# Transformer forward pass with two attention layers and two recurrent mixers

A Trainium2 kernel in Tile, and a series of changes to it. Each change is traced through the code, then its result is given.

The host code unrolls every projection into weight chunks, and the main loop walks their pieces: `weights` supplies a hi and a lo copy of the weights, `ck.mm` issues the matmuls, `others()` advances every active generator by one step, and the piece's post evacuates a finished PSUM bank. Activations are likewise kept as hi and lo halves in `XH`/`XL` and `OH`/`OL`, and each product sums three matmuls. PSUM is divided into two "w" banks, two "s" banks and four "d" banks. Tile inserts the semaphores, and `manual_schedule` is entered at the top, so correctness rests on the order in which the Python code emits writers and readers. `drain`, the `pre` hooks, `hold` and `deferred` make that order fit the tasks and their slots.

## The inputs

The reference program's inputs, by name, type and shape:

~~~text
x: float32 [1, 256, 1024]
positions: int32 [1, 256]
attn_norm: float32 [2, 1024]
w_qkv_a: float32 [1, 1024, 3072]
w_o_a: float32 [1, 1024, 1024]
kv_norm: float32 [1024]
w_kv_b: float32 [1024, 512]
w_q_b: float32 [1, 1024, 1024]
sinks_b: float32 [1, 16]
w_o_b: float32 [1, 1024, 1024]
ffn_norm: float32 [2, 1024]
w_up: float32 [2, 1024, 5632]
conv_w: float32 [2, 3, 5632]
conv_b: float32 [2, 5632]
w_down: float32 [2, 2816, 1024]
final_norm: float32 [1024]
norm_mix_pre_2: float32 [1, 1024]
norm_mix_post_2: float32 [1, 1024]
norm_mlp_pre_2: float32 [1, 1024]
norm_mlp_post_2: float32 [1, 1024]
w_in_2: float32 [1, 1024, 14352]
conv_a_2: float32 [1, 4, 4096]
a_log_2: float32 [1, 8]
dt_bias_2: float32 [1, 8]
norm_a_2: float32 [1, 256]
norm_b_2: float32 [1, 2048]
w_br_a_2: float32 [1, 2048, 1024]
w_br_b_2: float32 [1, 2048, 1024]
w_out_2: float32 [1, 1024, 1024]
w_up_2: float32 [1, 1024, 4096]
w_down_2: float32 [1, 4096, 1024]
~~~

## The kernel

This version passes the check below. Parts that the changes do not touch are left out, as marked.

~~~python
from contextlib import ExitStack
import numpy as np
import concourse.bass as bass
import concourse.tile as tile
from concourse import mybir
from concourse._compat import with_exitstack
F32 = mybir.dt.float32
F32R = mybir.dt.float32r
BF = mybir.dt.bfloat16
I32 = mybir.dt.int32
U8 = mybir.dt.uint8
AF = mybir.ActivationFunctionType
OP = mybir.AluOpType
AX = mybir.AxisListType
T = 256
D = 1024
EPS = 1e-6
LEVELS = 7
LA = 3
QUIET = False
SY = 3
HB = 6
RAW = 4
MAGIC = 12582912.0
SWAP = list(range(8, 16)) + list(range(8)) + list(range(16, 32))
QB_HEADS = [(p, 4 + p) for p in range(4)] + [(8 + p, 12 + p) for p in range(4)]
PRM = [("g_attn0", 8), ("g_attn1", 8), ("g_kv", 8), ("g_ffn0", 8), ("g_ffn1", 8), ("g_fin", 8),
       ("g_mixpre", 8), ("g_mixpost", 8), ("g_mlppre", 8), ("g_mlppost", 8),
       ("cw0", 132), ("cw1", 132), ("cb0", 44), ("cb1", 44), ("conv_a", 128),
       ("norm_a", 2), ("norm_b", 16), ("a_log", 8), ("dt_bias", 8), ("sinks", 16),
       ("invf", 1), ("sgn", 1)]
CST = [("ident", 128), ("le", 128), ("gt", 128), ("decw", 4 * 256), ("cosb", 256), ("sinb", 256)]
def offsets(spec):
    out, o = {}, 0
    for n, w in spec:
        out[n] = (o, o + w)
        o += w
    return out, o
PRM_O, PRM_N = offsets(PRM)
CST_O, CST_N = offsets(CST)
@with_exitstack
def body(ctx: ExitStack, tc: tile.TileContext, a, stop=None):
    nc = tc.nc
    V, S, PE, G = nc.vector, nc.scalar, nc.tensor, nc.gpsimd
    ctx.enter_context(tc.manual_schedule())
    one = ctx.enter_context(tc.tile_pool(name="one", bufs=1))
    wk = ctx.enter_context(tc.tile_pool(name="wk", bufs=2))
    ps = ctx.enter_context(tc.tile_pool(name="ps", bufs=1, space=bass.MemoryType.PSUM))
    def T1(shape, dt=F32, name=None):
        return one.tile(shape, dt, name=name)
    def TW(shape, tag, bufs=2, dt=F32):
        return wk.tile(shape, dt, name=tag, tag=tag, bufs=bufs)
    side = {"n": 0, "dbusy": False}
    def PT(tag="side"):
        if tag == "side":
            n = side["n"] = (side["n"] + 1) % 6
            tag = "s" if side["dbusy"] or n < 2 else "d"
        return ps.tile([128, 512], F32, name="ps_" + tag, tag=tag, bufs={"w": 2, "s": 2, "d": 4}[tag])
    xT = T1([128, 8, T], name="xT")
    XH, XL = T1([128, 8, T], F32R, "XH"), T1([128, 8, T], F32R, "XL")
    OH, OL = T1([128, 16, T], F32R, "OH"), T1([128, 16, T], F32R, "OL")
    REG = T1([128, 4096], name="REG")
    prm, cst = T1([128, PRM_N], name="prm"), T1([128, CST_N], name="cst")
    lvl = T1([128, LEVELS, 2, 128], U8, "lvl")
    def P_(n, i=None):
        lo, hi = PRM_O[n]
        return prm[:, lo:hi] if i is None else prm[:, lo + i:lo + i + 1]
    def C_(n):
        lo, hi = CST_O[n]
        return cst[:, lo:hi]
    nc.scalar.dma_start(prm, a["prm"])
    for b in range(4):
        nc.sync.dma_start(xT[:, 2 * b:2 * b + 2], a["x"][:, 2 * b:2 * b + 2])
    posi = TW([128, T], "e", 2, I32)
    nc.scalar.dma_start(posi, a["pos"])
    nc.scalar.dma_start(cst, a["cst"])
    lvli = REG[:, 0:LEVELS * 256].bitcast(I32)
    nc.scalar.dma_start(lvli, a["lvl"])
    ident = C_("ident")
    ones = T1([128, 1], name="ones")
    V.memset(ones, 1.0)
    mhalf = T1([128, 16], name="mhalf")
    V.memset(mhalf, -0.5)
    def bc(ap, n):
        return ap[:, None, :].to_broadcast([128, n, ap.shape[1]])
    def v2(t):
        return t.rearrange("p (a b) -> p a b", a=2)
    def mm(out, lhsT, rhs, start, stop):
        PE.matmul(out, lhsT, rhs, start=start, stop=stop, skip_group_check=True)
    def tr(out, in_):
        PE.transpose(out, in_, ident)
# ... lines 92 to 97 left out
    class Chunk:
        def __init__(self, src, cols, npieces, mm, pre=None, post=None):
            self.src, self.cols, self.np, self.mm = src, cols, npieces, mm
            self.pre, self.post = pre, post or {}
            self.bank = None
            self.join = self.quiet = False
    def add(ck):
        ck.i = len(chunks)
        chunks.append(ck)
        return ck
    def order():
        i = 0
        while i < len(chunks):
            g = chunks[i:i + 2] if chunks[i].join else chunks[i:i + 1]
            i += len(g)
            for s in range(g[0].np):
                pieces.extend((ck, s) for ck in g)
        seen = set()
        for ck, s in pieces:
            if (ck.i, s // 2) not in seen:
                seen.add((ck.i, s // 2))
                halves.append((ck, s // 2 * 2))
        where.update({(ck.i, s): n for n, (ck, s) in enumerate(halves)})
        last_of.extend([0] * len(halves))
        for i, (ck, s) in enumerate(pieces):
            last_of[where[ck.i, s // 2 * 2]] = i
    def emit_dma(n):
        ck, s = halves[n]
        w = ck.cols // ck.np * min(2, ck.np)
        raws[n] = TW([128, 1024], "raw", RAW)
        c = s * ck.cols // ck.np
        nc.sync.dma_start(raws[n][:, :w], ck.src[:, c:c + w])
    def emit_hi(n):
        ck, s = halves[n]
        w = ck.cols // ck.np * min(2, ck.np)
        hi = TW([128, 1024], "hi", LA + 1, F32R)
        S.activation(hi[:, :w], raws[n][:, :w], AF.Copy)
        parts[n] = [hi, w]
    def emit_lo(n):
        hi, w = parts[n]
        lo = TW([128, 1024], "lo", LA + 1, F32R)
        V.tensor_tensor(lo[:, :w], raws.pop(n)[:, :w], hi[:, :w].bitcast(F32), op=OP.subtract)
        parts[n] = (hi, lo)
    def ahead(i):
        while state["dma"] < len(halves) and state["dma"] < state["lo"] + RAW:
            emit_dma(state["dma"])
            state["dma"] += 1
        if state["lo"] < state["hi"]:
            emit_lo(state["lo"])
            state["lo"] += 1
        elif state["hi"] < len(halves) and (state["hi"] < LA + 1 or last_of[state["hi"] - LA - 1] < i):
            emit_hi(state["hi"])
            state["hi"] += 1
        else:
            return False
        return True
    def weights(i, ck, s):
        n = where[ck.i, s // 2 * 2]
        while state["lo"] <= n:
            assert ahead(i - 1)
        hi, lo = parts[n]
        w = ck.cols // ck.np
        c = slice(s % 2 * w, s % 2 * w + w)
        if last_of[n] == i:
            del parts[n]
        return hi[:, c], lo[:, c]
    active, running, used = [], [], {}
    def start(gen):
        active.append(gen)
        return gen
    def step(gen):
        running.append(gen)
        try:
            next(gen)
        except StopIteration:
            active.remove(gen)
        running.pop()
    def others():
        for g in list(active):
            if g in active and g not in running:
                step(g)
    def drain(gen):
        while gen in active:
            step(gen)
    RING = {"y": 2, "qk": 3, "qn": 2, "v": 4, "zg": 4, "DD": 3, "nLT": 3, "AT": 3, "z": 2}
    def hold(shape, tag):
        while used.get(tag, 0) >= RING[tag]:
            others()
        used[tag] = used.get(tag, 0) + 1
        if tag == "z":
            zn[0] += 1
            return REG[:, 3072 + 512 * (zn[0] % 2):3584 + 512 * (zn[0] % 2)].rearrange("p (a b) -> p a b", a=2)
        return TW(shape, tag, RING[tag])
    zn = [0]
    def free(*tags):
        for t in tags:
            used[t] -= 1
    def normed():
        drain(cur["stat"])
        drain(cur["renorm"])
    def wbank():
        if len(deferred) >= 4:
            drain(cur["stat"])
            late(1)
        if len(deferred) >= 2 and wn[0] % 4 in (2, 3):
            wn[0] += 1
            return PT("d")
        wn[0] += 1
        return PT("w")
    wn = [0]
    def waiting():
        return cur["stat"] in active or cur.get("renorm") in active
    def late(n=99):
        while deferred and n:
            deferred.pop(0)()
            n -= 1
    def wpost(post):
        def f(ck):
            if waiting():
                deferred.append(lambda: post(ck.bank))
            else:
                while deferred:
                    deferred.pop(0)()
                post(ck.bank)
        return f
    def drain_all():
        while active:
            others()
    def W_chunk(src, xs, post, pre=None):
        def m(ck, s, hi, lo):
            xh, xl = xs
            if s == 0:
                ck.bank = wbank()
            for kk in range(2):
                k = 2 * s + kk
                for f in range(2):
                    o = ck.bank[:, f * T:(f + 1) * T]
                    c = slice(kk * 256 + f * 128, kk * 256 + f * 128 + 128)
                    mm(o, hi[:, c], xh[:, k], k == 0 and f == 0, False)
                    mm(o, hi[:, c], xl[:, k], False, False)
                    mm(o, lo[:, c], xh[:, k], False, k == 7)
        return add(Chunk(src, 2048, 4, m, pre, {3: wpost(post)}))
    def X_chunk(src, xs, post, pre=None):
        def m(ck, s, hi, lo):
            xh, xl = xs
            if s == 0:
                ck.bank = wbank()
            for kk in range(2):
                k = 2 * s + kk
                for t in range(2):
                    o = ck.bank[:, t * T:(t + 1) * T]
                    c = slice(kk * T, kk * T + T)
                    tt = slice(t * 128, t * 128 + 128)
                    mm(o, xh[:, k, tt], hi[:, c], k == 0 and t == 0, False)
                    mm(o, xl[:, k, tt], hi[:, c], False, False)
                    mm(o, xh[:, k, tt], lo[:, c], False, k == 7)
        return add(Chunk(src, 2048, 4, m, pre, {3: wpost(post)}))
    def N_chunk(src, xs, n, post):
        def m(ck, s, hi, lo):
            xh, xl = xs
            ck.bank = wbank()
            o = ck.bank[:n, :T]
            for k in range(8):
                c = slice(k * n, k * n + n)
                mm(o, hi[:, c], xh[:, k], k == 0, False)
                mm(o, hi[:, c], xl[:, k], False, False)
                mm(o, lo[:, c], xh[:, k], False, k == 7)
        return add(Chunk(src, 8 * n, 1, m, None, {0: wpost(post)}))
    class DGroup:
        pass
    def D_chunk(grp, src, c, n, ops, post=None, pre=None, done=None, barrier=True):
        def m(ck, s, hi, lo):
            if c == 0:
                if s == 0:
                    grp.banks = [None] * 4
                    side["dbusy"] = True
                grp.banks[s] = PT("d")
            for f in range(2):
                o = grp.banks[s][:, f * T:(f + 1) * T]
                for kk in range(2):
                    xh, xl = ops(2 * c + kk)
                    w = slice(kk * 256 + f * 128, kk * 256 + f * 128 + 128)
                    last = c == n - 1 and kk == 1
                    mm(o, hi[:, w], xh, c == 0 and kk == 0 and f == 0, False)
                    mm(o, hi[:, w], xl, False, False)
                    mm(o, lo[:, w], xh, False, last)
        p = {}
        def dpost(s):
            if s == 3:
                side["dbusy"] = False
            post(s, grp.banks[s])
        if c == n - 1:
            for s in range(4):
                p[s] = (lambda s: lambda ck: dpost(s))(s)
        elif done is not None:
            p[3] = lambda ck: done(c)
        ck = add(Chunk(src, 2048, 4, m, pre, p))
        ck.quiet = QUIET and barrier and c == n - 1
        ck.join = barrier and c == n - 2
        return ck
    def slots(t):
        return OH[:, t % 16], OL[:, t % 16]
    def split_gain(k, g, hi, lo):
        S.activation(hi, xT[:, k], AF.Copy, scale=g)
        V.scalar_tensor_tensor(lo, xT[:, k], g, hi.bitcast(F32), op0=OP.mult, op1=OP.subtract)
    def split(src, hi, lo):
        S.activation(hi, src, AF.Copy)
        V.tensor_tensor(lo, src, hi.bitcast(F32), op=OP.subtract)
    class Norm:
        def __init__(self, tag="nacc"):
            self.acc, self.tag = None, tag
        def room(self, b):
            if b == 0:
                self.acc = TW([128, 512], self.tag, RING.get(self.tag, 1))
                return self.acc
            return TW([128, 512], "sq")
        def feed(self, b, sq):
            if b > 0:
                V.tensor_tensor(self.acc, self.acc, sq, op=OP.add)
            if b == 3:
                V.tensor_tensor(self.acc[:, :T], self.acc[:, :T], self.acc[:, T:], op=OP.add)
        def sums(self, out):
            for t in range(2):
                mm(out[:, t:t + 1], self.acc[:, t * 128:t * 128 + 128], ones, True, True)
    def square(src, sq=None):
        if sq is None:
            sq = TW([128, 512], "sq")
        S.activation(sq, src, AF.Square)
        return sq
    def rows(tok, n, bank):
        for t in range(n):
            tr(bank[:, t * 128:t * 128 + 128], tok[:, t:t + 1].to_broadcast([128, 128]))
    RB = T1([128, T], name="RB")
    RTOK = T1([128, 2], name="RTOK")
    def renorm():
        xn = {}
        def lo(b):
            V.tensor_tensor(XL[:, 2 * b:2 * b + 2], xn.pop(b), XH[:, 2 * b:2 * b + 2].bitcast(F32), op=OP.subtract)
            free("qn")
        for b in range(4):
            if b % 2 == 0:
                yield
            xn[b] = hold([128, 2, T], "qn")
            V.tensor_tensor(xn[b], TG[:, 2 * b:2 * b + 2], bc(RB, 2), op=OP.mult)
            S.activation(XH[:, 2 * b:2 * b + 2], xn[b], AF.Copy)
            if b > 0:
                lo(b - 1)
        lo(3)
    def sumsq(norm, c):
        norm.feed(c, square(xT[:, 2 * c:2 * c + 2], norm.room(c)))
    def stat(norm, g):
        for _ in range(SY):
            yield
        p = PT("s")
        norm.sums(p)
        m = TW([128, 2], "tok2", 4)
        V.tensor_scalar(m, p[:, :2], 1.0 / D, EPS, op0=OP.mult, op1=OP.add)
        G.tensor_tensor(RTOK, m, mhalf[:, :2], op=OP.pow)
        yield
        yield
        p = PT("s")
        rows(RTOK, 2, p)
        S.copy(RB, p[:, :T])
        if g:
            cur["renorm"] = start(renorm())
    cur = {}
    CT, ST = T1([128, T], name="CT"), T1([128, T], name="ST")
    CR, SR = T1([128, T], name="CR"), T1([128, T], name="SR")
    def angles():
        pf, ang, kq = TW([128, T], "e"), TW([128, T], "e"), TW([128, T], "u")
        V.tensor_copy(pf, posi)
        V.tensor_scalar(ang, pf, P_("invf"), None, op0=OP.mult)
        V.tensor_scalar(kq, ang, float(np.float32(0.15915494309189535)), MAGIC, op0=OP.mult, op1=OP.add)
        V.tensor_scalar(kq, kq, MAGIC, None, op0=OP.subtract)
        c1 = 6.28125
        c2 = float(np.float32(np.round((2 * np.pi - c1) * 2 ** 20) / 2 ** 20))
# ... lines 374 to 381 left out
        S.activation(ST, ang, AF.Sin)
        V.tensor_scalar(ST, ST, P_("sgn"), None, op0=OP.mult)
    def rope_rows():
        V.tensor_tensor(CR, CT, RB, op=OP.mult)
        V.tensor_tensor(SR, ST, RB, op=OP.mult)
    def rope(bank, out, C, S_):
        sw, t1 = TW([128, 512], "u"), TW([128, 512], "y")
        V.stream_shuffle(sw, bank, mask=SWAP)
        V.tensor_tensor(v2(t1), v2(bank), bc(C, 2), op=OP.mult)
        V.tensor_tensor(v2(sw), v2(sw), bc(S_, 2), op=OP.mult)
        V.tensor_tensor(out, v2(t1), v2(sw), op=OP.add)
    maskA, maskB, identb = T1([128, 128], BF, "maskA"), T1([128, 128], BF, "maskB"), T1([128, 128], BF, "identb")
    def masks2():
        t = TW([128, T], "e")
        V.tensor_tensor(t[:, :128], C_("le"), ident, op=OP.subtract)
        V.tensor_scalar(maskA, t[:, :128], -1e30, None, op0=OP.mult)
        V.tensor_tensor(t[:, 128:], C_("gt"), ident, op=OP.add)
        V.tensor_scalar(maskB, t[:, 128:], -1e30, None, op0=OP.mult)
        V.tensor_copy(identb, ident)
    def attend(q, k, v, slot, window=False, sink=None, delay=0, done=False):
# ... lines 402 to 428 left out
        for h in range(2):
            for qb, c in ((0, slice(0, 128)), (1, slice(128, 384))):
                i = 2 * h + qb
                S.activation(e[h][:, c], banks[h][:, c], AF.Exp, bias=nm[:, i:i + 1], scale=0.125,
                             accum_out=sums[:, i:i + 1])
        if sink is not None:
            es = TW([128, 4], "es", 4)
            for h in range(2):
                S.activation(es[:, 2 * h:2 * h + 2], nm[:, 2 * h:2 * h + 2], AF.Exp,
                             bias=P_("sinks", sink + h))
        yield
        if sink is not None:
# ... lines 441 to 443 left out
        for h in range(2):
            for qb, c in ((0, slice(0, 128)), (1, slice(128, 384))):
                i = 2 * h + qb
                V.tensor_scalar(e[h][:, c], e[h][:, c], ri[:, i:i + 1], None, op0=OP.mult)
        yield
        pT = [TW([128, 384], "h", HB) for _ in range(2)]
        for h in range(2):
            b = PT()
            for i in range(3):
                tr(b[:, i * 128:i * 128 + 128], e[h][:, i * 128:i * 128 + 128])
            S.copy(pT[h], b[:, :384])
        yield
        b = PT("s")
        for h in range(2):
            o = slice(64 * h, 64 * h + 64)
            mm(b[o, 0:256], v(0, h), pT[h][:, 0:256], True, False)
            mm(b[o, 128:256], v(1, h), pT[h][:, 256:384], False, True)
        yield
        split(b[:, :T], *slots(slot))
    VA = REG[:, 0:2048].rearrange("p (t c) -> p t c", t=2)
    xs0 = (XH, XL)
    xsR = (OH[:, 8:16], OL[:, 8:16])
    TG = REG[:, 2048:4096].rearrange("p (k t) -> p k t", k=8)
    def feed_x(b, g, xs, norm=None):
        s = slice(2 * b, 2 * b + 2)
        for k in (2 * b, 2 * b + 1):
            S.activation(TG[:, k], xT[:, k], AF.Copy, scale=g[:, k:k + 1])
        split(TG[:, s], xs[0][:, s], xs[1][:, s])
        if norm:
            sumsq(norm, b)
    def start_stat(norm, g=None):
        cur["stat"] = start(stat(norm, g))
    n0 = Norm()
    def v0_post(c):
        def f(bank):
            for t in range(2):
                S.activation(VA[:, t, c * 256:c * 256 + 256], bank[:, t * T:t * T + T], AF.Copy,
                             scale=RTOK[:, t:t + 1])
        return f
    att = {}
    def qk0_post(j):
        def f(bank):
            qk = hold([128, 2, T], "qk")
            rope(bank, qk, CT, ST)
            att[j] = start(attend(qk[:, 0], qk[:, 1],
                                  lambda t, h: VA[:, t, j * 128 + h * 64:j * 128 + h * 64 + 64],
                                  j, done=True))
        return f
    for c in range(4):
        X_chunk(a["wv0"][c], xsR, v0_post(c)).join = c == 0
    for j in range(8):
        W_chunk(a["wqk0"][j], xs0, qk0_post(j), normed if j == 0 else None)
    def resid(norm, s, bank, gains, targets, g=None):
        V.tensor_tensor(xT[:, 2 * s:2 * s + 2], xT[:, 2 * s:2 * s + 2], v2(bank), op=OP.add)
        feed_x(s, P_(gains[0]), targets[0], norm)
        if s == 3:
            start_stat(norm, gains[0] if g is None else g)
    def o_post(norm, gains, targets, g=None):
        return lambda s, bank: resid(norm, s, bank, gains, targets, g)
    def need(*js):
        def f():
            for j in js:
                while j not in att:
                    others()
                drain(att[j])
        return f
    g0 = DGroup()
    nf0 = Norm()
    for c in range(4):
        D_chunk(g0, a["wo0"][c], c, 4, slots, o_post(nf0, ["g_ffn0"], [xsR]),
                need(2 * c, 2 * c + 1))
    RAWCH = 3
    def evac(u, bank, raw):
        if raw:
            V.tensor_tensor(u, v2(bank), bc(RB, 2), op=OP.mult)
        else:
            S.copy(u, v2(bank))
    def ffn(l, dpost):
        cw, cb = "cw%d" % l, "cb%d" % l
        tasks = {}
        def act(j, bank):
            u = TW([128, 2, T], "u")
            y = hold([128, 2, T], "y")
            evac(u, bank, j < RAWCH)
            for i in range(2):
                t = j + 22 * i
                S.activation(y[:, i], u[:, i] if j < RAWCH else bank[:, i * T:i * T + T], AF.Identity, bias=P_(cb, t), scale=P_(cw, 3 * t + 2))
            yield
            for i in range(2):
                t = j + 22 * i
                V.scalar_tensor_tensor(y[:, i, 1:], u[:, i, :T - 1], P_(cw, 3 * t + 1), y[:, i, 1:],
                                       op0=OP.mult, op1=OP.add)
                V.scalar_tensor_tensor(y[:, i, 2:], u[:, i, :T - 2], P_(cw, 3 * t), y[:, i, 2:],
                                       op0=OP.mult, op1=OP.add)
            sg = TW([128, T], "e")
            S.activation(sg, y[:, 0], AF.Silu)
            yield
            V.tensor_tensor(sg, sg, y[:, 1], op=OP.mult)
            free("y")
            split(sg, *slots(j % 8))
        def post(j):
            def f(bank):
                tasks[j] = start(act(j, bank))
                step(tasks[j])
            return f
        def pre(c):
            def f():
                drain(tasks[2 * c])
                drain(tasks[2 * c + 1])
            return f
        grp = DGroup()
        def dchunk(c):
            D_chunk(grp, a["wd%d" % l][c], c, 11, lambda t: slots(t % 8), dpost, pre(c))
        for j in range(22):
            W_chunk(a["wu%d" % l][j], xsR if j < RAWCH else xs0, post(j),
                    normed if j == RAWCH else None).join = j == 0
            if j % 2 == 1 and j >= 5:
                dchunk((j - 5) // 2)
        dchunk(9)
        dchunk(10)
    n1 = Norm()
    def ffn0_post(s, bank):
        def second():
            for k in range(8):
                if k % 2 == 0:
                    yield
                split_gain(k, P_("g_kv", k), XH[:, k], XL[:, k])
        resid(n1, s, bank, ["g_attn1"], [xsR], False)
        if s == 3:
            cur["renorm"] = start(second())
    ffn(0, ffn0_post)
    KB, VB = [REG[:, 2048 + 512 * i:2560 + 512 * i].rearrange("p (a t) -> p a t", a=2) for i in range(2)]
    NSINK = T1([128, 16], name="NSINK")
    def k1_post(bank):
        rope(bank, KB, CR, SR)
    def v1_post(bank):
        for t in range(2):
            S.activation(VB[:, t], bank[:, t * T:t * T + T], AF.Copy, scale=RTOK[:, t:t + 1])
# ... lines 582 to 593 left out
    def q1_post(c):
        def f(bank):
            if c == 0:
                rope_rows()
                V.tensor_scalar(NSINK, P_("sinks"), -1.0, None, op0=OP.mult)
            step(start(q1_task(c, bank)))
        return f
    def kv1_post(bank):
        k1_post(bank)
        kready.append(1)
    for c in range(2):
        W_chunk(a["wq1"][c], xsR, q1_post(c)).join = c == 0
    W_chunk(a["wk1"][0], xs0, kv1_post, normed)
    X_chunk(a["wv1"][0], xs0, v1_post)
    for c in range(2, 4):
        W_chunk(a["wq1"][c], xsR, q1_post(c))
    g1 = DGroup()
    nf1 = Norm()
    for c in range(4):
        D_chunk(g1, a["wo1"][c], c, 4, slots, o_post(nf1, ["g_ffn1"], [xsR]),
                need(2 * c, 2 * c + 1))
    GF = T1([128, 8], name="GF")
    na, nb = Norm(), Norm("y")
    RB1 = CR
    RT1 = T1([128, 2], name="RT1")
    def stat2():
        for _ in range(SY):
            yield
        p = PT("s")
        na.sums(p)
        nb.sums(p[:, 2:])
        m = TW([128, 2], "tok2", 4)
        V.tensor_scalar(m, p[:, :2], 1.0 / D, EPS, op0=OP.mult, op1=OP.add)
        sx = TW([128, 2], "tok2", 4)
        V.tensor_scalar(sx, p[:, 2:4], 1.0 / D, None, op0=OP.mult)
        G.tensor_tensor(RT1, m, mhalf[:, :2], op=OP.pow)
        V.tensor_tensor(sx, sx, RT1, op=OP.mult)
        V.tensor_tensor(sx, sx, RT1, op=OP.mult)
        V.tensor_scalar(sx, sx, EPS, None, op0=OP.add)
        G.tensor_tensor(RTOK, sx, mhalf[:, :2], op=OP.pow)
        V.tensor_tensor(RTOK, RTOK, RT1, op=OP.mult)
        yield
        yield
        p = PT("s")
        rows(RTOK, 2, p)
        rows(RT1, 2, p[:, T:])
        S.copy(RB, p[:, :T])
        S.copy(RB1, p[:, T:])
        cur["renorm"] = start(renorm())
    def resid2(s, bank):
        if s == 0:
            V.tensor_tensor(GF, P_("g_fin"), P_("g_mixpre"), op=OP.mult)
        V.tensor_tensor(xT[:, 2 * s:2 * s + 2], xT[:, 2 * s:2 * s + 2], v2(bank), op=OP.add)
        feed_x(s, GF, xsR, na)
        sq = nb.room(s)
        for i in range(2):
            S.activation(sq[:, i * T:i * T + T], xT[:, 2 * s + i], AF.Square, scale=P_("g_fin", 2 * s + i))
        nb.feed(s, sq)
        if s == 3:
            cur["stat"] = start(stat2())
    ffn(1, resid2)
    DEC = REG[:, 0:8 * 384].rearrange("p (h c) -> p h c", h=8)
    NH = 8
    BETA, NBETA = T1([128, 2, 8], name="BETA"), T1([128, 2, 8], name="NBETA")
    GG = T1([128, 2, 8], name="GG")
    x1done = {}
    def x1_task():
        for k in range(8):
            yield
            V.scalar_tensor_tensor(xT[:, k], xT[:, k], P_("g_fin", k), RB1, op0=OP.mult, op1=OP.mult)
    def decay_task(bank):
        b16 = TW([128, T], "e")
        S.copy(b16[:16], bank[:16, :T])
        yield
        p = PT("s")
# ... lines 669 to 700 left out
        def spread(h):
            gx = TW([128, 384], "h", HB)
            V.tensor_scalar(gx[:, 0:128], C_("le"), GG[:, 0, h:h + 1], None, op0=OP.mult)
            V.tensor_copy(gx[:, 128:256], GG[:, 0, h:h + 1].to_broadcast([128, 128]))
            V.tensor_scalar(gx[:, 256:384], C_("le"), GG[:, 1, h:h + 1], None, op0=OP.mult)
            return gx
# ... lines 707 to 720 left out
    def mask(h):
        d = DEC[:, h].rearrange("p (b c) -> p b c", b=3)[:, 0:3:2]
        V.tensor_tensor(d, d, bc(C_("le"), 2), op=OP.mult)
    ONES128 = ones.to_broadcast([128, 128])
    def bda_post(bank):
        cur["dec"] = start(decay_task(bank))
        cur["x1"] = start(x1_task())
    def conv4(src, u, y, base):
        for i in range(2):
            S.activation(y[:, i], src[:, i], AF.Copy, scale=P_("conv_a", 4 * base[i] + 3))
        yield
        for i in range(2):
            for s in range(1, 4):
                V.scalar_tensor_tensor(y[:, i, s:], u[:, i, :T - s], P_("conv_a", 4 * base[i] + 3 - s),
                                       y[:, i, s:], op0=OP.mult, op1=OP.add)
    vt, sz, delta = {}, {}, {}
    def conv_silu(bank, base, out, raw):
        u = TW([128, 2, T], "u")
        y = hold([128, 2, T], "y")
        evac(u, bank, raw)
        yield from conv4(u if raw else v2(bank), u, y, base)
        while "dec" not in cur or cur["dec"] in active:
            yield
        S.activation(out, y, AF.Silu)
        free("y")
# ... lines 746 to 757 left out
    def delta_task(h, bank):
# ... lines 759 to 790 left out
        DD = hold([128, 2, 2, 128], "DD")
# ... lines 792 to 799 left out
        for s in range(1, LEVELS):
# ... lines 801 to 804 left out
            X = TW([128, 2, 128], "X")
# ... lines 806 to 838 left out
        for e in range(2):
            c = slice(e * 128, e * 128 + 128)
            mm(p[:, e * T:e * T + T], z[:, 0, c], AT[:, 0:256], True, False)
            mm(p[:, e * T + 128:e * T + T], z[:, 1, c], AT[:, 256:384], False, True)
        free("z", "AT")
        sq = square(p)
        zg = sz.pop(h)
        for e in range(2):
            V.scalar_tensor_tensor(zg[:, e], p[:, e * T:e * T + T], P_("norm_a", e), zg[:, e],
                                   op0=OP.mult, op1=OP.mult)
        yield
        p = PT()
        for t in range(2):
            for e in range(2):
                mm(p[:, t:t + 1], sq[:, e * T + t * 128:e * T + t * 128 + 128], ones, e == 0, e == 1)
        tok, rt = TW([128, 4], "tok4", 4), TW([128, 4], "rt4", 4)
        V.tensor_scalar(tok[:, :2], p[:, :2], 1.0 / 256, EPS, op0=OP.mult, op1=OP.add)
        G.tensor_tensor(rt[:, :2], tok[:, :2], mhalf[:, :2], op=OP.pow)
        yield
        p = PT()
        rows(rt, 2, p)
        V.tensor_tensor(zg, zg, bc(p[:, :T], 2), op=OP.mult)
        yield
        split(zg, OH[:, 2 * h:2 * h + 2], OL[:, 2 * h:2 * h + 2])
        free("zg")
    def z_post(h):
        def f(bank):
            if h == 0:
                step(start(z0_task(bank)))
                return
            drain(cur["dec"])
            z = hold([128, 2, T], "zg")
            S.activation(z, v2(bank), AF.Silu)
            sz[h] = z
        return f
    def z0_task(bank):
        z = hold([128, 2, T], "zg")
        evac(z, bank, True)
        while cur["dec"] in active:
            yield
        S.activation(z, z, AF.Silu)
        sz[0] = z
    def qka_post(h):
        def f(bank):
            delta[h] = start(delta_task(h, bank))
            step(delta[h])
        return f
    def va_post(h):
        def f(bank):
            step(start(v_task(h, bank)))
        return f
# ... lines 890 to 896 left out
    GA = REG[:, 0:2048].rearrange("p (k t) -> p k t", k=8)
    GB = REG[:, 2048:4096].rearrange("p (k t) -> p k t", k=8)
    def gate_post(dst, c, pre=None):
        def f(bank):
            if pre:
                pre()
            S.activation(dst[:, 2 * c:2 * c + 2], v2(bank), AF.Sigmoid)
        return f
    vbt, szb, ret, qkr = {}, {}, {}, {}
    dadone = [0]
    def rotary(bank, out):
        A, B = TW([128, 2, T], "u"), TW([128, 2, T], "y")
        V.tensor_tensor(A, v2(bank), bc(C_("cosb"), 2), op=OP.mult)
        V.tensor_tensor(B, v2(bank), bc(C_("sinb"), 2), op=OP.mult)
        V.tensor_tensor(out[:, 0], A[:, 0], B[:, 1], op=OP.subtract)
        V.tensor_tensor(out[:, 1], A[:, 1], B[:, 0], op=OP.add)
    def ret_task(h):
# ... lines 914 to 928 left out
        for g in range(2):
            yield
            p = PT()
            for e in range(2):
                v = vbt[h, g]
                c = slice(e * 128, e * 128 + 128)
                mm(p[:, e * T:e * T + T], v[:, 0, c], sT[:, 0:256], True, False)
                mm(p[:, e * T + 128:e * T + T], v[:, 1, c], sT[:, 256:384], False, True)
            free("v")
            sqs.append(square(p))
            zg = szb[h][g]
            for e in range(2):
                V.scalar_tensor_tensor(zg[:, e], p[:, e * T:e * T + T], P_("norm_b", 4 * h + 2 * g + e),
                                       zg[:, e], op0=OP.mult, op1=OP.mult)
        V.tensor_tensor(sqs[0], sqs[0], sqs[1], op=OP.add)
        yield
# ... lines 945 to 951 left out
        yield
        p = PT()
        rows(rt, 2, p)
        for g in range(2):
            V.tensor_tensor(szb[h][g], szb[h][g], bc(p[:, :T], 2), op=OP.mult)
        while dadone[0] < 2 * h + 2:
            yield
        for g in range(2):
            s = slice(4 * h + 2 * g, 4 * h + 2 * g + 2)
            split(szb[h][g], OH[:, s], OL[:, s])
            free("zg")
            yield
    def qkb_post(h, i):
        def f(bank):
            o = hold([128, 2, T], "qn")
            rotary(bank, o)
            qkr[h, i] = o
            if i == 1:
                ret[h] = start(ret_task(h))
        return f
    def vb_post(h, c):
        def f(bank):
            v = hold([128, 2, 256], "v")
            for t in range(2):
                S.copy(v[:, t], bank[:, t * T:t * T + T])
            vbt[h, c] = v
        return f
    def gb_post(h, c):
        def f(bank):
            z = hold([128, 2, T], "zg")
            S.activation(z, v2(bank), AF.Silu)
            szb.setdefault(h, []).append(z)
        return f
    def da_post(s, bank):
        V.tensor_tensor(GA[:, 2 * s:2 * s + 2], GA[:, 2 * s:2 * s + 2], v2(bank), op=OP.mult)
        dadone[0] = 8
    def da_done(c):
        dadone[0] = c + 1
    ga_ = DGroup()
    da = [0]
    def da_chunk():
        c = da[0]
        da[0] += 1
        def pre():
            for h in (range(NH) if c == 0 else (c,)):
                drain(delta[h])
        D_chunk(ga_, a["wbra"][c], c, 8, slots, da_post, pre, da_done, False)
    for h in range(4):
        for i in range(2):
            W_chunk(a["wqkb"][2 * h + i], xs0, qkb_post(h, i))
        if h > 0 and da[0] < 8:
            da_chunk()
        for c in range(2):
            X_chunk(a["wvb"][2 * h + c], xs0, vb_post(h, c))
        if h > 0 and da[0] < 8:
            da_chunk()
        for c in range(2):
            W_chunk(a["wgb"][2 * h + c], xs0, gb_post(h, c))
        if h > 0 and da[0] < 8:
            da_chunk()
        if h == 0:
            for c in range(4):
                W_chunk(a["wga"][c], xs0,
                        gate_post(GA, c, (lambda: [drain(delta[i]) for i in range(NH)]) if c == 0 else None))
    for c in range(4):
        W_chunk(a["wgb2"][c], xs0, gate_post(GB, c))
    def db_post(s, bank):
        t = TW([128, 2, T], "y")
        V.tensor_tensor(t, GB[:, 2 * s:2 * s + 2], v2(bank), op=OP.mult)
        V.tensor_tensor(t, t, GA[:, 2 * s:2 * s + 2], op=OP.add)
        split(t, XH[:, 2 * s:2 * s + 2], XL[:, 2 * s:2 * s + 2])
    gb_ = DGroup()
    for c in range(8):
        D_chunk(gb_, a["wbrb"][c], c, 8, slots, db_post, (lambda h: lambda: drain(ret[h]))(c // 2), None, False)
    def xslots(t):
        return XH[:, t], XL[:, t]
    YG = REG[:, 0:2048].rearrange("p (k t) -> p k t", k=8)
    def post_norm(norm, g, tok_scale, then):
        p = PT("s")
        norm.sums(p)
        m = TW([128, 2], "tok2", 4)
        r = TW([128, 2], "tokr", 2)
        if tok_scale is None:
            V.tensor_scalar(m, p[:, :2], 1.0 / D, EPS, op0=OP.mult, op1=OP.add)
            G.tensor_tensor(r, m, mhalf[:, :2], op=OP.pow)
        else:
            V.tensor_scalar(m, p[:, :2], 1.0 / D, None, op0=OP.mult)
            V.tensor_tensor(m, m, tok_scale, op=OP.mult)
            V.tensor_tensor(m, m, tok_scale, op=OP.mult)
            V.tensor_scalar(m, m, EPS, None, op0=OP.add)
            G.tensor_tensor(r, m, mhalf[:, :2], op=OP.pow)
            V.tensor_tensor(r, r, tok_scale, op=OP.mult)
        p = PT("s")
        rows(r, 2, p)
        for s in range(4):
            y = YG[:, 2 * s:2 * s + 2]
            x = xT[:, 2 * s:2 * s + 2]
            V.tensor_tensor(y, y, bc(p[:, :T], 2), op=OP.mult)
            V.tensor_tensor(x, x, y, op=OP.add)
            then(s)
    nmix, nmlp, nout = Norm(), Norm(), Norm()
    def banked(norm, g, fin):
        def f(s, bank):
            sq = square(bank, norm.room(s))
            for i in range(2):
                S.activation(YG[:, 2 * s + i], bank[:, i * T:i * T + T], AF.Copy, scale=P_(g, 2 * s + i))
            norm.feed(s, sq)
            if s == 3:
                fin()
        return f
    def mix_fin():
        drain(cur["x1"])
        def then(s):
            for k in (2 * s, 2 * s + 1):
                split_gain(k, P_("g_mlppre", k), XH[:, k], XL[:, k])
            sumsq(nmlp, s)
        post_norm(nmix, "g_mixpost", None, then)
        start_stat(nmlp)
    gw = DGroup()
    for c in range(4):
        D_chunk(gw, a["wout"][c], c, 4, xslots, banked(nmix, "g_mixpost", mix_fin))
    mtask = {}
    def m_act(j, bank):
        t = TW([128, 2, T], "y")
        V.tensor_scalar(t, v2(bank), 0.0, None, op0=OP.max)
        yield
        S.activation(t, t, AF.Square)
        yield
        s = slice((2 * j) % 16, (2 * j) % 16 + 2)
        split(t, OH[:, s], OL[:, s])
    def m_post(j):
        def f(bank):
            mtask[j] = start(m_act(j, bank))
            step(mtask[j])
        return f
    R2 = T1([128, 2], name="R2")
    def out_fin():
        drain(cur["stat"])
        V.tensor_tensor(R2, RTOK, RTOK, op=OP.mult)
        def then(s):
            nc.sync.dma_start(a["out"][:, 2 * s:2 * s + 2], xT[:, 2 * s:2 * s + 2])
        post_norm(nout, "g_mlppost", R2, then)
    gm = DGroup()
    def m_down(c):
        D_chunk(gm, a["wd2"][c], c, 16, slots, banked(nout, "g_mlppost", out_fin),
                lambda: drain(mtask[c]))
    for j in range(16):
        W_chunk(a["wu2"][j], xs0, m_post(j)).join = j == 0
        if j >= 1:
            m_down(j - 1)
    m_down(15)
    order()
    for b in range(4):
        feed_x(b, P_("g_attn0"), xsR, n0)
    start_stat(n0, "g_attn0")
    masks2()
    while ahead(-1):
        pass
    angles()
    V.tensor_copy(lvl.rearrange("p a b c -> p (a b c)"), lvli)
    lim = len(pieces) if stop is None else sum(1 for p in pieces if p[0].i < stop)
    for i, (ck, s) in enumerate(pieces[:lim]):
        if s == 0 and ck.pre:
            ck.pre()
        if s == 0 and ck.quiet:
            while ahead(i):
                pass
        hi, lo = weights(i, ck, s)
        ck.mm(ck, s, hi, lo)
        others()
        f = ck.post.get(s)
        if f:
            f(ck)
        if deferred and not waiting():
            late(1)
        if not ck.quiet or s == ck.np - 1:
            ahead(i)
            if state["lo"] < where[ck.i, s // 2 * 2] + LA:
# ... lines 1130 to 1134 left out
def pack(inp):
    f = np.float32
    def A(n):
        return np.asarray(inp[n])
    def wc(w, cols):
        return w[:, cols].reshape(8, 128, len(cols)).transpose(1, 0, 2).reshape(128, -1)
    def wset(w, collist):
        return np.ascontiguousarray(np.stack([wc(w, c) for c in collist]))
    def dset(w):
        n = w.shape[0] // 256
        return np.ascontiguousarray(
            w.reshape(n, 2, 128, 4, 256).transpose(0, 2, 3, 1, 4).reshape(n, 128, 2048))
# ... lines 1147 to 1186 left out
    def vec(v):
        return v.reshape(-1, 128).T
    def row(v):
        return np.broadcast_to(v[None], (128, v.shape[0]))
# ... lines 1191 to 1216 left out
    J, I = r(256)[:, None], r(256)[None, :]
# ... lines 1218 to 1235 left out
def build(nc, arrays, stop=None):
    a = {k: nc.dram_tensor("in_" + k, v.shape, mybir.dt.from_np(v.dtype), kind="ExternalInput").ap()
         for k, v in arrays.items()}
    a["out"] = nc.dram_tensor("out_x", (128, 8, T), F32, kind="ExternalOutput").ap()
    with tile.TileContext(nc) as tc:
        body(tc, a, stop)
def kernel(**inputs):
    import concourse.bacc as bacc
    from concourse.bass_utils import run_bass_kernel_spmd
    arrays = pack(inputs)
    nc = bacc.Bacc("TRN2", target_bir_lowering=False, num_devices=1)
    build(nc, arrays)
    r = run_bass_kernel_spmd(nc, [{"in_" + k: v for k, v in arrays.items()}], core_ids=[0])
    y = r.results[0]["out_x"]
    return np.ascontiguousarray(y.transpose(2, 1, 0).reshape(1, T, D))
~~~

## The check

Each version is built for the chip and then run in the instruction-level simulator with its race detector on. The run must end, and the outputs must be finite and agree with the reference within bounds. A version can fail by a data race (a PSUM bank conflict among them), a semaphore race, a deadlock, NaN or inf, wrong values, a read of memory that it has not written, or a refusal by the build. The simulator fills memory that was never written with NaN and refuses most reads of bytes that still belong to an earlier tile. Tile gives a tile its slot at its first write; tiles of one tag take their slots in the order in which the code first writes them, while other ready work may be reordered; a deadlock over slots is found when the kernel is built.

## Change 1, to the kernel above

~~~diff
--- before.py
+++ after.py
@@ -17,7 +17,7 @@
 EPS = 1e-6
 LEVELS = 7
 LA = 3
-QUIET = False
+QUIET = True
 SY = 3
 HB = 6
 RAW = 4
@@ -302,6 +302,7 @@
         V.scalar_tensor_tensor(lo, xT[:, k], g, hi.bitcast(F32), op0=OP.mult, op1=OP.subtract)
     def split(src, hi, lo):
         S.activation(hi, src, AF.Copy)
+        yield
         V.tensor_tensor(lo, src, hi.bitcast(F32), op=OP.subtract)
     class Norm:
         def __init__(self, tag="nacc"):
@@ -453,24 +454,38 @@
                 tr(b[:, i * 128:i * 128 + 128], e[h][:, i * 128:i * 128 + 128])
             S.copy(pT[h], b[:, :384])
         yield
-        b = PT("s")
+        b = PT()
         for h in range(2):
             o = slice(64 * h, 64 * h + 64)
             mm(b[o, 0:256], v(0, h), pT[h][:, 0:256], True, False)
             mm(b[o, 128:256], v(1, h), pT[h][:, 256:384], False, True)
-        yield
-        split(b[:, :T], *slots(slot))
+        o = TW([128, T], "e")
+        S.copy(o, b[:, :T])
+        yield from split(o, *slots(slot))
     VA = REG[:, 0:2048].rearrange("p (t c) -> p t c", t=2)
     xs0 = (XH, XL)
     xsR = (OH[:, 8:16], OL[:, 8:16])
     TG = REG[:, 2048:4096].rearrange("p (k t) -> p k t", k=8)
-    def feed_x(b, g, xs, norm=None):
+    TG = REG[:, 2048:4096].rearrange("p (k t) -> p k t", k=8)
+    fed = {}
+    def feed_x(b, g, xs, norm, norm2=None, g2=None):
         s = slice(2 * b, 2 * b + 2)
         for k in (2 * b, 2 * b + 1):
             S.activation(TG[:, k], xT[:, k], AF.Copy, scale=g[:, k:k + 1])
-        split(TG[:, s], xs[0][:, s], xs[1][:, s])
-        if norm:
-            sumsq(norm, b)
+        S.activation(xs[0][:, s], TG[:, s], AF.Copy)
+        sq = square(xT[:, s], norm.room(b))
+        if norm2:
+            sq2 = norm2.room(b)
+            for i in range(2):
+                S.activation(sq2[:, i * T:i * T + T], xT[:, 2 * b + i], AF.Square, scale=g2[:, 2 * b + i:2 * b + i + 1])
+        yield
+        V.tensor_tensor(xs[1][:, s], TG[:, s], xs[0][:, s].bitcast(F32), op=OP.subtract)
+        norm.feed(b, sq)
+        if norm2:
+            norm2.feed(b, sq2)
+    def feed(b, *p):
+        fed[b] = start(feed_x(b, *p))
+        step(fed[b])
     def start_stat(norm, g=None):
         cur["stat"] = start(stat(norm, g))
     n0 = Norm()
@@ -495,7 +510,7 @@
         W_chunk(a["wqk0"][j], xs0, qk0_post(j), normed if j == 0 else None)
     def resid(norm, s, bank, gains, targets, g=None):
         V.tensor_tensor(xT[:, 2 * s:2 * s + 2], xT[:, 2 * s:2 * s + 2], v2(bank), op=OP.add)
-        feed_x(s, P_(gains[0]), targets[0], norm)
+        feed(s, P_(gains[0]), targets[0], norm)
         if s == 3:
             start_stat(norm, gains[0] if g is None else g)
     def o_post(norm, gains, targets, g=None):
@@ -540,7 +555,7 @@
             yield
             V.tensor_tensor(sg, sg, y[:, 1], op=OP.mult)
             free("y")
-            split(sg, *slots(j % 8))
+            yield from split(sg, *slots(j % 8))
         def post(j):
             def f(bank):
                 tasks[j] = start(act(j, bank))
@@ -644,11 +659,7 @@
         if s == 0:
             V.tensor_tensor(GF, P_("g_fin"), P_("g_mixpre"), op=OP.mult)
         V.tensor_tensor(xT[:, 2 * s:2 * s + 2], xT[:, 2 * s:2 * s + 2], v2(bank), op=OP.add)
-        feed_x(s, GF, xsR, na)
-        sq = nb.room(s)
-        for i in range(2):
-            S.activation(sq[:, i * T:i * T + T], xT[:, 2 * s + i], AF.Square, scale=P_("g_fin", 2 * s + i))
-        nb.feed(s, sq)
+        feed(s, GF, xsR, na, nb, P_("g_fin"))
         if s == 3:
             cur["stat"] = start(stat2())
     ffn(1, resid2)
@@ -859,7 +870,7 @@
         rows(rt, 2, p)
         V.tensor_tensor(zg, zg, bc(p[:, :T], 2), op=OP.mult)
         yield
-        split(zg, OH[:, 2 * h:2 * h + 2], OL[:, 2 * h:2 * h + 2])
+        yield from split(zg, OH[:, 2 * h:2 * h + 2], OL[:, 2 * h:2 * h + 2])
         free("zg")
     def z_post(h):
         def f(bank):
@@ -958,9 +969,8 @@
             yield
         for g in range(2):
             s = slice(4 * h + 2 * g, 4 * h + 2 * g + 2)
-            split(szb[h][g], OH[:, s], OL[:, s])
+            yield from split(szb[h][g], OH[:, s], OL[:, s])
             free("zg")
-            yield
     def qkb_post(h, i):
         def f(bank):
             o = hold([128, 2, T], "qn")
@@ -1015,11 +1025,13 @@
                         gate_post(GA, c, (lambda: [drain(delta[i]) for i in range(NH)]) if c == 0 else None))
     for c in range(4):
         W_chunk(a["wgb2"][c], xs0, gate_post(GB, c))
+    mixes = {}
     def db_post(s, bank):
         t = TW([128, 2, T], "y")
         V.tensor_tensor(t, GB[:, 2 * s:2 * s + 2], v2(bank), op=OP.mult)
         V.tensor_tensor(t, t, GA[:, 2 * s:2 * s + 2], op=OP.add)
-        split(t, XH[:, 2 * s:2 * s + 2], XL[:, 2 * s:2 * s + 2])
+        mixes[s] = start(split(t, XH[:, 2 * s:2 * s + 2], XL[:, 2 * s:2 * s + 2]))
+        step(mixes[s])
     gb_ = DGroup()
     for c in range(8):
         D_chunk(gb_, a["wbrb"][c], c, 8, slots, db_post, (lambda h: lambda: drain(ret[h]))(c // 2), None, False)
@@ -1069,7 +1081,8 @@
         start_stat(nmlp)
     gw = DGroup()
     for c in range(4):
-        D_chunk(gw, a["wout"][c], c, 4, xslots, banked(nmix, "g_mixpost", mix_fin))
+        D_chunk(gw, a["wout"][c], c, 4, xslots, banked(nmix, "g_mixpost", mix_fin),
+                (lambda c: lambda: drain(mixes[c]))(c))
     mtask = {}
     def m_act(j, bank):
         t = TW([128, 2, T], "y")
@@ -1078,7 +1091,7 @@
         S.activation(t, t, AF.Square)
         yield
         s = slice((2 * j) % 16, (2 * j) % 16 + 2)
-        split(t, OH[:, s], OL[:, s])
+        yield from split(t, OH[:, s], OL[:, s])
     def m_post(j):
         def f(bank):
             mtask[j] = start(m_act(j, bank))
@@ -1102,7 +1115,10 @@
     m_down(15)
     order()
     for b in range(4):
-        feed_x(b, P_("g_attn0"), xsR, n0)
+        feed(b, P_("g_attn0"), xsR, n0)
+        if b > 0:
+            drain(fed[b - 1])
+    drain(fed[3])
     start_stat(n0, "g_attn0")
     masks2()
     while ahead(-1):
~~~

The change makes `split` and `feed_x` generators that yield between the hi and lo halves, adapts their callers, copies `attend`'s output to SBUF from a `PT()` bank, and sets `QUIET`. Two things are to be checked: whether each lo half and `norm.feed` resumed after a yield is emitted before its first reader, and whether the "sq" tiles live across `feed_x`'s yield fit that tag's two slots.

`attend`, `act`, `delta_task`, `ret_task` and `m_act` now delegate with `yield from split(...)`, so the drains in `need`, `pre(c)` and the other D-chunk hooks run both halves. `wout` chunk c reads k = 2c and 2c + 1 of `XH` and `XL`, the pair that `mixes[c]` writes, and its hook drains `mixes[c]`.

`feed` steps `fed[b]` once inside a post, and the next piece calls `others()` before its own post. After block 3, the next piece's matmuls read only k = 0 and 1 of `xsR`; its `others()` emits the lo half of k = 6 and 7, which piece s = 3 reads. `stat` stands behind `fed[3]` in `active` and reaches `norm.sums(p)` on its fourth step, while `fed[3]` ends on its next. Every reader follows its writer.

For b = 0, `room` returns an accumulator. For b > 0, `feed_x` writes one "sq" tile, or two with `norm2`, and reads them before the next post writes more. At startup `drain(fed[1])` precedes `feed(3)`, so at most two tiles are live. Two slots suffice. The new bank of `attend` is read by `S.copy(o, b[:, :T])` in the step that fills it, so a "d" slot given by `PT()` is not kept across a yield.

Verdict: it passes the check.

Result: the version passed the check.

## Change 2, on top of change 1

~~~diff
--- before.py
+++ after.py
@@ -17,7 +17,7 @@
 EPS = 1e-6
 LEVELS = 7
 LA = 3
-QUIET = True
+QUIET = False
 SY = 3
 HB = 6
 RAW = 4
@@ -454,7 +454,7 @@
                 tr(b[:, i * 128:i * 128 + 128], e[h][:, i * 128:i * 128 + 128])
             S.copy(pT[h], b[:, :384])
         yield
-        b = PT()
+        b = PT("s")
         for h in range(2):
             o = slice(64 * h, 64 * h + 64)
             mm(b[o, 0:256], v(0, h), pT[h][:, 0:256], True, False)
~~~

The change sets `QUIET` back to `False` and takes the output bank of `attend` from `PT("s")` instead of `PT()`. Two things are to be checked: whether every earlier "s" tile whose slot that bank takes has had its last reader emitted, and whether `ahead`, now called throughout the last chunk of a D group, reuses "hi" and "lo" slots only after their last matmul.

`PT("s")` leaves `side["n"]` untouched, and the tag has two slots. In `attend`, four matmuls fill `b`, and `S.copy(o, b[:, :T])` reads it before any yield; `split` then reads only `o`. `stat` likewise reads its sums and its rows in the step that writes them, and each transposed bank goes to `S.copy(pT[h], b[:, :384])` at once.

The kernel above, given as passing, asks for the same tag at the same step of `attend` with the same `PT()` numbering, but keeps `b` across a yield until `split` reads it. Here the bank is requested at the same point and returned a step sooner, so no later "s" tile waits longer.

With `QUIET` false, `ahead(i)` follows every piece. "hi" and "lo" have LA + 1 = 4 slots, so half n takes the slot of half n - 4. `emit_hi` requires `last_of[state["hi"] - LA - 1] < i`, so that half's last matmul is already emitted; `emit_lo` comes only after its `emit_hi`. Both tags are reused in order.

Verdict: it passes the check.

Result: the version passed the check.

## Change 3, on top of change 2

~~~diff
--- before.py
+++ after.py
@@ -486,6 +486,9 @@
     def feed(b, *p):
         fed[b] = start(feed_x(b, *p))
         step(fed[b])
+    def fed_all():
+        for b in range(4):
+            drain(fed[b])
     def start_stat(norm, g=None):
         cur["stat"] = start(stat(norm, g))
     n0 = Norm()
@@ -1116,9 +1119,7 @@
     order()
     for b in range(4):
         feed(b, P_("g_attn0"), xsR, n0)
-        if b > 0:
-            drain(fed[b - 1])
-    drain(fed[3])
+    fed_all()
     start_stat(n0, "g_attn0")
     masks2()
     while ahead(-1):
~~~

The change adds `fed_all` and, at startup, calls `feed` for all four blocks before draining any of them. Two things are to be checked: whether each "sq" tile written in `feed_x` can get one of that tag's two slots at its first write, and whether every `fed[b]` has finished its lo half and `norm.feed` before `xsR` and the accumulator of `n0` are read.

`feed(0)` squares into the "nacc" accumulator; `feed(1)`, `feed(2)` and `feed(3)` each write one "sq" tile, with two slots for the tag. The third tile's first write, on ScalarE, is emitted before `norm.feed(1)`, the VectorE read that ends the first tile. That read needs only the accumulator and the first tile. Ahead of it in this stretch VectorE has the lo halves of blocks 0 and 1, whose hi halves ScalarE wrote before reaching the third square.

So ScalarE waits at the third square while VectorE runs on, reads the first tile and frees its slot. Nothing on VectorE up to that read depends on the waiting square, and no circle forms.

`fed_all` drains `fed[0]` to `fed[3]` in order, and each drain resumes one generator to its end: lo half, then `norm.feed`. The fold of the accumulator's two halves comes in block 3, after all three additions. `start_stat` and the loop over `pieces` stand after `fed_all()`, so `xsR` and the accumulator are complete before any reader.

Verdict: it passes the check.

Result: the version passed the check.

## Change 4, to the kernel above

~~~diff
--- before.py
+++ after.py
@@ -302,6 +302,7 @@
         V.scalar_tensor_tensor(lo, xT[:, k], g, hi.bitcast(F32), op0=OP.mult, op1=OP.subtract)
     def split(src, hi, lo):
         S.activation(hi, src, AF.Copy)
+        yield
         V.tensor_tensor(lo, src, hi.bitcast(F32), op=OP.subtract)
     class Norm:
         def __init__(self, tag="nacc"):
@@ -859,7 +860,7 @@
         rows(rt, 2, p)
         V.tensor_tensor(zg, zg, bc(p[:, :T], 2), op=OP.mult)
         yield
-        split(zg, OH[:, 2 * h:2 * h + 2], OL[:, 2 * h:2 * h + 2])
+        yield from split(zg, OH[:, 2 * h:2 * h + 2], OL[:, 2 * h:2 * h + 2])
         free("zg")
     def z_post(h):
         def f(bank):
@@ -958,9 +959,8 @@
             yield
         for g in range(2):
             s = slice(4 * h + 2 * g, 4 * h + 2 * g + 2)
-            split(szb[h][g], OH[:, s], OL[:, s])
+            yield from split(szb[h][g], OH[:, s], OL[:, s])
             free("zg")
-            yield
     def qkb_post(h, i):
         def f(bank):
             o = hold([128, 2, T], "qn")
@@ -1015,11 +1015,13 @@
                         gate_post(GA, c, (lambda: [drain(delta[i]) for i in range(NH)]) if c == 0 else None))
     for c in range(4):
         W_chunk(a["wgb2"][c], xs0, gate_post(GB, c))
+    mixes = {}
     def db_post(s, bank):
         t = TW([128, 2, T], "y")
         V.tensor_tensor(t, GB[:, 2 * s:2 * s + 2], v2(bank), op=OP.mult)
         V.tensor_tensor(t, t, GA[:, 2 * s:2 * s + 2], op=OP.add)
-        split(t, XH[:, 2 * s:2 * s + 2], XL[:, 2 * s:2 * s + 2])
+        mixes[s] = start(split(t, XH[:, 2 * s:2 * s + 2], XL[:, 2 * s:2 * s + 2]))
+        step(mixes[s])
     gb_ = DGroup()
     for c in range(8):
         D_chunk(gb_, a["wbrb"][c], c, 8, slots, db_post, (lambda h: lambda: drain(ret[h]))(c // 2), None, False)
@@ -1069,7 +1071,8 @@
         start_stat(nmlp)
     gw = DGroup()
     for c in range(4):
-        D_chunk(gw, a["wout"][c], c, 4, xslots, banked(nmix, "g_mixpost", mix_fin))
+        D_chunk(gw, a["wout"][c], c, 4, xslots, banked(nmix, "g_mixpost", mix_fin),
+                (lambda c: lambda: drain(mixes[c]))(c))
     mtask = {}
     def m_act(j, bank):
         t = TW([128, 2, T], "y")
~~~

The change puts a `yield` between the two halves of `split`, delegates to it with `yield from` in `delta_task` and `ret_task`, and starts it as tasks in `mixes` from `db_post`. Two things are to be checked: whether each `wout` chunk reads `XH` and `XL` only after its `mixes[c]` has finished, and whether both halves of `split` are emitted at every one of its call sites.

`db_post` starts `mixes[s]` and steps it once, which writes the hi half of k = 2s and 2s + 1. `wout` chunk c reads `xslots` 2c and 2c + 1, and its `pre` drains `mixes[c]`, which emits the lo half. That place holds.

With a `yield` in its body, `split` is a generator function: a plain call builds a generator object and emits nothing. Two sites gained `yield from` and one gained `start`. `attend`, `act`, `m_act` and `feed_x` still call it plainly.

The first of these to run is `split(TG[:, s], xs[0][:, s], xs[1][:, s])` in `feed_x`, called at startup for four blocks with `xsR`, which is `OH[:, 8:16]` and `OL[:, 8:16]`. `TG` is filled, but neither half is written. The first chunk, `X_chunk(a["wv0"][c], xsR, v0_post(c))`, then issues `mm(o, xh[:, k, tt], hi[:, c], k == 0 and t == 0, False)` with k = 0, reading `OH[:, 8]`, which nothing has written. The other three plain calls lie behind this chunk, so `OH` is met unwritten here first.

Verdict: it reads memory that it has not written, or goes out of bounds.

Result: the version read memory that it had not written, or went out of bounds.

~~~text
RuntimeError: Attempt to read data for sbuf tensor OH_69 (id: 9) accessed memory that's uninitialized
~~~

## Change 5, on top of change 1

~~~diff
--- before.py
+++ after.py
@@ -555,7 +555,7 @@
             yield
             V.tensor_tensor(sg, sg, y[:, 1], op=OP.mult)
             free("y")
-            yield from split(sg, *slots(j % 8))
+            split(sg, *slots(j % 8))
         def post(j):
             def f(bank):
                 tasks[j] = start(act(j, bank))
~~~

The change replaces `yield from split(sg, *slots(j % 8))` in `act` with the plain call `split(sg, *slots(j % 8))`. Two things are to be checked: whether `tasks[j]`, once drained by `pre(c)`, has left the current `sg` in both `OH` and `OL` for the D chunk, and whether each "e" slot holding `sg` is reused only after the last read of `sg`.

In the version it starts from, `split` contains a `yield`, so calling it only creates a generator object. In `act` that object is now dropped: neither `S.activation(hi, src, AF.Copy)` nor the lo subtraction is emitted. The task itself still ends, after `free("y")`, so `drain(tasks[2 * c])` in `pre(c)` returns normally without either half.

D chunk c of `ffn` then reads `slots(t % 8)` for t = 2c and 2c + 1, rows 0 to 7 of `OH` and `OL`. Those rows were last written in the first attention, where `qk0_post(j)` passes slot j for j = 0 to 7. They hold finite values, so no unwritten memory is read. All eleven chunks of `ffn(0)` multiply `wd0` by attention outputs in place of the 22 gated activations, and `resid` adds the product to `xT`.

For the "e" tag, `sg` is written by the Silu and last accessed by `V.tensor_tensor(sg, sg, y[:, 1], op=OP.mult)`. Its slot is safe to reuse, yet the product computed there reaches no reader, so the output is wrong.

Verdict: it gives wrong values.

Result: the version gave wrong values.

~~~text
output 0 (1, 256, 1024): relative error 1.250e+00 (under 2e-2 is asked for); farthest at (0, 87, 358): -7.95102596282959 for 2.3946902751922607
~~~

## Change 6, to the kernel above

~~~diff
--- before.py
+++ after.py
@@ -17,8 +17,6 @@
 EPS = 1e-6
 LEVELS = 7
 LA = 3
-QUIET = False
-SY = 3
 HB = 6
 RAW = 4
 MAGIC = 12582912.0
@@ -74,7 +72,7 @@
     posi = TW([128, T], "e", 2, I32)
     nc.scalar.dma_start(posi, a["pos"])
     nc.scalar.dma_start(cst, a["cst"])
-    lvli = REG[:, 0:LEVELS * 256].bitcast(I32)
+    lvli = REG[:, 2048:2048 + LEVELS * 256].bitcast(I32)
     nc.scalar.dma_start(lvli, a["lvl"])
     ident = C_("ident")
     ones = T1([128, 1], name="ones")
@@ -265,7 +263,7 @@
         return add(Chunk(src, 8 * n, 1, m, None, {0: wpost(post)}))
     class DGroup:
         pass
-    def D_chunk(grp, src, c, n, ops, post=None, pre=None, done=None, barrier=True):
+    def D_chunk(grp, src, c, n, ops, post=None, pre=None, done=None, quiet=True):
         def m(ck, s, hi, lo):
             if c == 0:
                 if s == 0:
@@ -292,8 +290,7 @@
         elif done is not None:
             p[3] = lambda ck: done(c)
         ck = add(Chunk(src, 2048, 4, m, pre, p))
-        ck.quiet = QUIET and barrier and c == n - 1
-        ck.join = barrier and c == n - 2
+        ck.quiet = quiet and c == n - 1
         return ck
     def slots(t):
         return OH[:, t % 16], OL[:, t % 16]
@@ -329,7 +326,7 @@
             tr(bank[:, t * 128:t * 128 + 128], tok[:, t:t + 1].to_broadcast([128, 128]))
     RB = T1([128, T], name="RB")
     RTOK = T1([128, 2], name="RTOK")
-    def renorm():
+    def renorm(g):
         xn = {}
         def lo(b):
             V.tensor_tensor(XL[:, 2 * b:2 * b + 2], xn.pop(b), XH[:, 2 * b:2 * b + 2].bitcast(F32), op=OP.subtract)
@@ -338,7 +335,9 @@
             if b % 2 == 0:
                 yield
             xn[b] = hold([128, 2, T], "qn")
-            V.tensor_tensor(xn[b], TG[:, 2 * b:2 * b + 2], bc(RB, 2), op=OP.mult)
+            for i in range(2):
+                k = 2 * b + i
+                V.scalar_tensor_tensor(xn[b][:, i], xT[:, k], g[:, k:k + 1], RB, op0=OP.mult, op1=OP.mult)
             S.activation(XH[:, 2 * b:2 * b + 2], xn[b], AF.Copy)
             if b > 0:
                 lo(b - 1)
@@ -346,7 +345,11 @@
     def sumsq(norm, c):
         norm.feed(c, square(xT[:, 2 * c:2 * c + 2], norm.room(c)))
     def stat(norm, g):
-        for _ in range(SY):
+        for c in range(4):
+            if c % 2 == 0:
+                yield
+            sumsq(norm, c)
+        for _ in range(3):
             yield
         p = PT("s")
         norm.sums(p)
@@ -359,7 +362,7 @@
         rows(RTOK, 2, p)
         S.copy(RB, p[:, :T])
         if g:
-            cur["renorm"] = start(renorm())
+            cur["renorm"] = start(renorm(P_(g)))
     cur = {}
     CT, ST = T1([128, T], name="CT"), T1([128, T], name="ST")
     CR, SR = T1([128, T], name="CR"), T1([128, T], name="SR")
@@ -463,14 +466,10 @@
     VA = REG[:, 0:2048].rearrange("p (t c) -> p t c", t=2)
     xs0 = (XH, XL)
     xsR = (OH[:, 8:16], OL[:, 8:16])
-    TG = REG[:, 2048:4096].rearrange("p (k t) -> p k t", k=8)
-    def feed_x(b, g, xs, norm=None):
-        s = slice(2 * b, 2 * b + 2)
-        for k in (2 * b, 2 * b + 1):
-            S.activation(TG[:, k], xT[:, k], AF.Copy, scale=g[:, k:k + 1])
-        split(TG[:, s], xs[0][:, s], xs[1][:, s])
-        if norm:
-            sumsq(norm, b)
+    def feed_x(b, gains, targets):
+        for g, (h, l) in zip(gains, targets):
+            for k in (2 * b, 2 * b + 1):
+                split_gain(k, P_(g, k) if isinstance(g, str) else g[:, k:k + 1], h[:, k], l[:, k])
     def start_stat(norm, g=None):
         cur["stat"] = start(stat(norm, g))
     n0 = Norm()
@@ -495,7 +494,7 @@
         W_chunk(a["wqk0"][j], xs0, qk0_post(j), normed if j == 0 else None)
     def resid(norm, s, bank, gains, targets, g=None):
         V.tensor_tensor(xT[:, 2 * s:2 * s + 2], xT[:, 2 * s:2 * s + 2], v2(bank), op=OP.add)
-        feed_x(s, P_(gains[0]), targets[0], norm)
+        feed_x(s, gains, targets)
         if s == 3:
             start_stat(norm, gains[0] if g is None else g)
     def o_post(norm, gains, targets, g=None):
@@ -512,7 +511,7 @@
     for c in range(4):
         D_chunk(g0, a["wo0"][c], c, 4, slots, o_post(nf0, ["g_ffn0"], [xsR]),
                 need(2 * c, 2 * c + 1))
-    RAWCH = 3
+    RAWCH = 4
     def evac(u, bank, raw):
         if raw:
             V.tensor_tensor(u, v2(bank), bc(RB, 2), op=OP.mult)
@@ -617,7 +616,15 @@
     RB1 = CR
     RT1 = T1([128, 2], name="RT1")
     def stat2():
-        for _ in range(SY):
+        for c in range(4):
+            if c % 2 == 0:
+                yield
+            sumsq(na, c)
+            sq = nb.room(c)
+            for i in range(2):
+                S.activation(sq[:, i * T:i * T + T], xT[:, 2 * c + i], AF.Square, scale=P_("g_fin", 2 * c + i))
+            nb.feed(c, sq)
+        for _ in range(4):
             yield
         p = PT("s")
         na.sums(p)
@@ -639,16 +646,12 @@
         rows(RT1, 2, p[:, T:])
         S.copy(RB, p[:, :T])
         S.copy(RB1, p[:, T:])
-        cur["renorm"] = start(renorm())
+        cur["renorm"] = start(renorm(GF))
     def resid2(s, bank):
         if s == 0:
             V.tensor_tensor(GF, P_("g_fin"), P_("g_mixpre"), op=OP.mult)
         V.tensor_tensor(xT[:, 2 * s:2 * s + 2], xT[:, 2 * s:2 * s + 2], v2(bank), op=OP.add)
-        feed_x(s, GF, xsR, na)
-        sq = nb.room(s)
-        for i in range(2):
-            S.activation(sq[:, i * T:i * T + T], xT[:, 2 * s + i], AF.Square, scale=P_("g_fin", 2 * s + i))
-        nb.feed(s, sq)
+        feed_x(s, [GF], [xsR])
         if s == 3:
             cur["stat"] = start(stat2())
     ffn(1, resid2)
@@ -1062,9 +1065,7 @@
     def mix_fin():
         drain(cur["x1"])
         def then(s):
-            for k in (2 * s, 2 * s + 1):
-                split_gain(k, P_("g_mlppre", k), XH[:, k], XL[:, k])
-            sumsq(nmlp, s)
+            feed_x(s, ["g_mlppre"], [xs0])
         post_norm(nmix, "g_mixpost", None, then)
         start_stat(nmlp)
     gw = DGroup()
@@ -1102,7 +1103,7 @@
     m_down(15)
     order()
     for b in range(4):
-        feed_x(b, P_("g_attn0"), xsR, n0)
+        feed_x(b, ["g_attn0"], [xsR])
     start_stat(n0, "g_attn0")
     masks2()
     while ahead(-1):
~~~

The change drops `TG`, computes square sums inside `stat` and `stat2`, makes `renorm` read `xT`, raises `RAWCH`, moves `lvli`, and marks last D chunks quiet instead of joining them. Two things are to be checked: whether banks held by posts in `deferred` during the longer statistics are released before `wbank` needs their slots, and whether `renorm(GF)` finishes reading `xT` before `x1_task` rescales it.

"w" has two slots, and a post in `deferred` holds its bank until `waiting()` is false or `wbank` finds four of them. The printed chunks through `ffn(1)` call `wbank` 4 + 8 + 22 + 6 + 22 = 62 times. The next two calls, with fewer than two deferred, return `PT("w")`. At the third, `wn[0]` is 64; two posts are deferred, but 64 % 4 is 0, so it takes `PT("w")` too. Chunks have at most four pieces, so its first matmul comes by the ninth piece.

`stat2` now yields twice among the squares, four times after them and twice after the sums. `rows` is emitted in its ninth step, behind that matmul, and `manual_schedule` keeps PE's instructions in the order written. The matmul waits for a slot, the slots for the posts, the posts for `renorm` and `RB`, and `RB` for `rows`. The circle closes; weight loads then exhaust their four "raw" slots.

`x1_task` is started by `bda_post`, which waits in `deferred` until `renorm` has ended, so `renorm` has read every k of `xT` before the first is rescaled. That order holds.

Verdict: it deadlocks.

Result: the version deadlocked.

~~~text
DeadlockException: Deadlock detected!
Tile ps_w_7732 (needed by I-7733, InstMatmult from kernel.py::87) is waiting for a slot of tag 'w' of pool 'ps' (bufs=2); all of that tag's slots are held by ps_w_7567, ps_w_7582.
Tile raw_7806 (needed by I-7807, InstDMACopy from kernel.py::127) is waiting for a slot of tag 'raw' (without tag= or offset=, a tile's tag is its name) of pool 'wk' (bufs=4); all of that tag's slots are held by raw_7641, raw_7683, raw_7716, raw_7779.
If the tiles on a line above must be live at the same time, raise bufs= for their tag or give some of them another tag.
  line 1248, in kernel: build(nc, arrays)
  line 1241, in build: with tile.TileContext(nc) as tc:
~~~
